# A change to a kernel

A Trainium2 kernel in Tile. Each change is traced through the code before it is run; then its result is given, and at the end why.

## The inputs

From the reference program:

~~~python
D_MODEL = 2048
BATCH = 1
SEQ = 256
DEPTH = 1
HEAD_DIM = 64
N_MIX_HEADS = D_MODEL // HEAD_DIM
A_HEADS = 3 * N_MIX_HEADS // 8
B_GROUPS = N_MIX_HEADS // 4
C_HEADS = N_MIX_HEADS - A_HEADS - B_GROUPS
A_WIDTH = A_HEADS * HEAD_DIM
B_WIDTH = B_GROUPS * HEAD_DIM
C_WIDTH = C_HEADS * HEAD_DIM
D_MIX = A_WIDTH + B_WIDTH + C_WIDTH
DILATED_PATTERNS = ((128, 1), (512, 4), (2048, 16))
BLOCK = 128
REL_BUCKETS = 32
REL_MAX_DISTANCE = 2048
CHUNK = 128
W_LORA = 64
A_LORA = 64
G_LORA = 256
C_LORA = W_LORA + A_LORA + G_LORA
C_IN_COLS = 3 * C_WIDTH + C_LORA
RWKV_GN_EPS = 64e-5
MEM_TOKENS = 256
MEM_HEADS = 4
MEM_HEAD_DIM = 128
MEM_INNER = MEM_HEADS * MEM_HEAD_DIM
D_FF = 5632
CONV_WIDTH = 3
IN_COLS = 3 * A_WIDTH + 2 * B_WIDTH + C_IN_COLS
NORM_EPS = 1e-6
NEG_INF = -1e30
kernel_name = 'hybrid_dilated_sgu_rwkv7_block'
_drawn_inputs = setup_inputs
def setup_inputs(seed: int = 0) -> dict:
    key = jax.random.key(seed)
    keys = jax.random.split(key, 40)
    counter = [0]
    def nxt():
        kk = keys[counter[0]]
        counter[0] += 1
        return kk
    def nrm(shape, scale=1.0):
        return scale * jax.random.normal(nxt(), shape, jnp.float32)
    def gain(shape):
        return 1.0 + nrm(shape, 0.1)
    L = DEPTH
    return {
        'x': nrm((BATCH, SEQ, D_MODEL)),
        'mem': nrm((BATCH, MEM_TOKENS, D_MODEL)),
        'rel_bias_table': nrm((REL_BUCKETS, A_HEADS), 0.5),
        'sandwich_gains': gain((L, 6, D_MODEL)),
        'mem_src_gain': gain((L, D_MODEL)),
        'w_in': nrm((L, D_MODEL, IN_COLS), D_MODEL ** -0.5),
        'w_out': nrm((L, D_MIX, D_MODEL), D_MIX ** -0.5),
        'attn_out_gain': gain((L, A_WIDTH)),
        'sgu_norm_gain': gain((L, B_WIDTH)),
        'sgu_w': nrm((L, B_GROUPS, CHUNK, CHUNK), CHUNK ** -0.5),
        'sgu_b': gain((L, B_GROUPS, CHUNK)),
        'sgu_out_gain': gain((L, B_WIDTH)),
        'rwkv_mu': jax.random.uniform(nxt(), (L, C_IN_COLS), jnp.float32),
        'rwkv_w0': nrm((L, C_WIDTH), 0.5),
        'rwkv_w_up': nrm((L, W_LORA, C_WIDTH), W_LORA ** -0.5),
        'rwkv_a0': nrm((L, C_WIDTH), 0.1),
        'rwkv_a_up': nrm((L, A_LORA, C_WIDTH), A_LORA ** -0.5),
        'rwkv_g_up': nrm((L, G_LORA, C_WIDTH), G_LORA ** -0.5),
        'rwkv_k_k': gain((L, C_WIDTH)),
        'rwkv_k_a': gain((L, C_WIDTH)),
        'rwkv_r_k': nrm((L, C_HEADS, HEAD_DIM), 0.1),
        'rwkv_ln_gain': gain((L, C_WIDTH)),
        'rwkv_ln_bias': nrm((L, C_WIDTH), 0.01),
        'mem_wq': nrm((L, D_MODEL, MEM_INNER), D_MODEL ** -0.5),
        'mem_wkv': nrm((L, D_MODEL, 2 * MEM_INNER), D_MODEL ** -0.5),
        'mem_wo': nrm((L, MEM_INNER, D_MODEL), MEM_INNER ** -0.5),
        'ffn_w_up': nrm((L, D_MODEL, 2 * D_FF), D_MODEL ** -0.5),
        'ffn_conv_w': nrm((L, CONV_WIDTH, 2 * D_FF), CONV_WIDTH ** -0.5),
        'ffn_conv_b': nrm((L, 2 * D_FF), 0.01),
        'ffn_w_down': nrm((L, D_FF, D_MODEL), D_FF ** -0.5),
    }
def setup_inputs(seed=0):
    import zlib
    import numpy as np
    out = dict(_drawn_inputs(seed))
    spreads = {}
    factors = {'rwkv_a0': 3.41, 'rwkv_k_k': 8.0, 'rwkv_ln_bias': 8.0, 'ffn_conv_b': 7.985}
    for name, (base, spread) in spreads.items():
        noise = np.random.default_rng([zlib.crc32(name.encode()), seed]).standard_normal(out[name].shape)
        drawn = base * np.exp(spread * noise) if base else spread * noise
        out[name] = jnp.asarray(drawn.astype(out[name].dtype))
    for name, factor in factors.items():
        out[name] = (out[name] * factor).astype(out[name].dtype)
    return out
~~~

## The kernel

This version passes the check below. Parts that the changes do not touch are left out, as marked.

~~~python
import math
from contextlib import ExitStack
import numpy as np
import concourse.bacc as bacc
import concourse.bass as bass
import concourse.tile as tile
from concourse import mybir
from concourse.bass_utils import run_bass_kernel_spmd
from concourse.masks import make_identity
F32 = mybir.dt.float32
F32R = mybir.dt.float32r
U32 = mybir.dt.uint32
AF = mybir.ActivationFunctionType
ALU = mybir.AluOpType
AX = mybir.AxisListType
PSUM = bass.MemoryType.PSUM
P = 128
D = 2048
S = 256
KT = D // P
A_HEADS = 12
A_W = 768
B_W = 512
C_W = 768
COL_Q, COL_K, COL_V = 0, 768, 1536
COL_BU, COL_BG = 2304, 2816
COL_C = 3328
COL_CR, COL_CK, COL_CV = COL_C, COL_C + 768, COL_C + 1536
COL_LO = COL_C + 2304
D_FF = 5632
FT = D_FF // P
KAPPA = math.exp(-0.5)
NEG = -1e30
REL_BUCKETS = 32
REL_MAX_DISTANCE = 2048
# ... lines 36 to 53 left out
    def __init__(self, per):
        self.per = per
        self.hi = []
        self.lo = []
    def h(self, k):
        return self.hi[k // self.per][:, k % self.per, :]
    def l(self, k):
        return self.lo[k // self.per][:, k % self.per, :]
class Concat:
    def __init__(self, parts):
        self.parts = parts
    def _at(self, k):
        for x, n in self.parts:
            if k < n:
                return x, k
            k -= n
    def h(self, k):
        x, i = self._at(k)
        return x.h(i)
    def l(self, k):
        x, i = self._at(k)
        return x.l(i)
AHEAD = 1500
RAW = 1024
RAW_BUFS = 4
UNIT = 2.6
SUBST = 3.0
TAIL = 3
PEC = 0.15
PE_ENGINE = mybir.EngineType.PE
WAIT = object()
class Lanes:
    def __init__(self, tc):
        self.tc = tc
        self.lanes = []
        self.t = 0.0
        self.last = None
    def add(self, gen):
        self.lanes.append([gen, self.t])
# ... lines 93 to 111 left out
    def advance(self, dt):
        self.t += dt
        for lane in list(self.lanes):
            while lane in self.lanes and lane[1] <= self.t and self.step(lane):
                pass
    def drain(self, until):
        while not until():
            n = 0
            for lane in sorted(self.lanes, key=lambda x: x[1])[:]:
                n += self.step(lane)
                if until():
                    return
            assert n or until(), ("lanes are stuck", [(l[0].gi_frame.f_lineno, l[0].gi_yieldfrom.gi_frame.f_lineno if l[0].gi_yieldfrom else 0) for l in self.lanes])
def hybrid_block(tc, a, out, dbg=None):
    nc = tc.nc
    dbg = dbg or {}
    with ExitStack() as ctx:
        cp = ctx.enter_context(tc.tile_pool(name="cp", bufs=1))
        wp = ctx.enter_context(tc.tile_pool(name="wp", bufs=1))
        hp = ctx.enter_context(tc.tile_pool(name="hp", bufs=1))
        dp = ctx.enter_context(tc.tile_pool(name="dp", bufs=1, space=bass.MemoryType.DRAM))
        pp = ctx.enter_context(tc.tile_pool(name="pp", bufs=1, space=PSUM))
        L = Lanes(tc)
        uid = [0]
        def nm(s):
            uid[0] += 1
            return f"{s}_{uid[0]}"
        def mk(pool, tag, bufs, shape=(P, 512), dt=F32):
            t = pool.tile(list(shape), dt, tag=tag, bufs=bufs, name=nm(tag))
            return t
        def view(t_, **kw):
            keys = " ".join(kw)
            return t_.rearrange(f"p ({keys}) -> p {keys}", **kw)
        def mmps():
            return mk(pp, "mm", 4)
        def auxp():
            return mk(pp, "auxp", 2)
        def auxq():
            return mk(pp, "auxq", 2)
        def small(n, tag="small", bufs=16):
            return mk(cp, tag, bufs, (P, 16))[:, :n]
        def dump(key, ap):
            if key in dbg:
                nc.sync.dma_start(dbg[key], ap)
        early = {}
        def raw_load(src, k0, nk, c0, nco, ahead=AHEAD):
            if (k0, nk, c0, nco) in early:
                return early.pop((k0, nk, c0, nco))
            raw = mk(wp, "raw", RAW_BUFS, (P, RAW))
            rv = raw[:, :nk * nco].rearrange("p (k c) -> p k c", k=nk)
            with tc.high_priority(offset=ahead):
                nc.sync.dma_start(rv, src[k0 * P:(k0 + nk) * P, c0:c0 + nco]
                                  .rearrange("(k p) c -> p k c", p=P))
            return rv
        def split(rv, nk, nco):
            hi = mk(wp, "hi", 3, (P, 1024), F32R)
            lo = mk(wp, "lo", 3, (P, 1024), F32R)
            hv = hi[:, :nk * nco].rearrange("p (k c) -> p k c", k=nk)
            lv = lo[:, :nk * nco].rearrange("p (k c) -> p k c", k=nk)
            with tc.high_priority(offset=AHEAD):
                nc.scalar.copy(hv, rv)
                with tc.issue_after(gcopy.ins):
                    nc.vector.tensor_tensor(lv, rv, hv.bitcast(F32), op=ALU.subtract)
            return hv, lv
        def units(src, kts, c0, nco):
            per_raw = RAW // nco
            per = 1024 // nco
            i = 0
            while i < len(kts):
# ... lines 181 to 188 left out
                i += n
        def wstat(src, c0, nco, X, kts=None):
            kts = kts or list(range(KT))
            nt = nco // P
# ... lines 193 to 207 left out
            return [p[:, :S] for p in ps]
        def xstat(src, kts, c0, nco, X, ps, first=True, last=True, tail=1):
            nk = len(kts)
            hold = []
# ... lines 212 to 232 left out
        def rstd_of(ss, n, mean, eps):
            t = small(n)
            nc.vector.tensor_scalar(t, ss, mean, eps, op0=ALU.mult, op1=ALU.add)
            return rsqrt(t, n)
        def rsqrt(t, n):
            r = small(n)
            last_pow[0] = nc.gpsimd.tensor_tensor(r, t, mhalf[:, :n], op=ALU.pow)
            return r
        def first_sums(part):
            s = small(1, "fs", 4)
            nc.vector.tensor_reduce(s, part[:, :3], axis=AX.X, op=ALU.add)
            nc.vector.tensor_scalar(s, s, 1.0 / D, 1e-6, op0=ALU.mult, op1=ALU.add)
            return s
        def row_rstd(part, s):
            t = small(1)
            nc.vector.scalar_tensor_tensor(t, part[:, 3:4], 1.0 / D, s, op0=ALU.mult, op1=ALU.add)
            return rsqrt(t, 1)
        def bcast_row(vec, new, eng=None):
            ts = []
            for c in range(vec.shape[0] // 512):
                t = new()
                (eng or nc.gpsimd).dma_start(t, vec[c * 512:(c + 1) * 512].partition_broadcast(P))
                ts.append(t)
            return ts
        def put_hi_lo(hi, lo, ps, scale=None):
            if scale is None:
                r = nc.scalar.copy(hi, ps)
                nc.vector.tensor_tensor(lo, ps, hi.bitcast(F32), op=ALU.subtract)
            else:
                r = nc.scalar.activation(hi, ps, AF.Copy, scale=scale)
                nc.vector.scalar_tensor_tensor(lo, ps, scale, hi.bitcast(F32), op0=ALU.mult,
                                               op1=ALU.subtract)
            return r
        def transposed(X, src, gcol, new):
            for j in range(KT // 2):
# ... lines 268 to 280 left out
                yield 1.5
        def row_factors(src, tmp, pins=(None,) * 4):
            r = mk(cp, "rs", 3, (P, 2))
            part = mk(cp, "rpart", 2, (P, 8))
# ... lines 285 to 294 left out
        def over_rows(r):
            ps = auxp()
            for t in range(2):
                nc.tensor.matmul(ps[:, t * P:(t + 1) * P], lhsT=r[:, t:t + 1].to_broadcast([P, P]), rhs=ident,
                                 start=True, stop=True)
            row = mk(cp, "rrow", 1, (P, S))
            nc.vector.tensor_copy(row, ps[:, :S])
            return row
        def load_rows(src, new, eng, second=None):
            r = [[], []]
            for c in range(4):
                if second and c == 1:
                    second()
                for t in range(2):
                    g = new()
                    eng.dma_start(g, src[t * P:(t + 1) * P, c * 512:(c + 1) * 512])
                    r[t].append(g)
            return r
        def hbuf():
            return mk(hp, "h", 16, dt=F32R)
        def hbuf32():
            return mk(hp, "h", 16)
# ... lines 317 to 319 left out
        sp = start.enter_context(tc.tile_pool(name="sp", bufs=1))
        grow = sp.tile([4 * KT, P], F32, name="grow")
# ... lines 322 to 324 left out
            def first_weights():
                early[0, 8, COL_LO, P] = raw_load(a["w_in"][0], 0, 8, COL_LO, P, 0)
            xt = load_rows(x2d, lambda: mk(sp, "x", 8), nc.sync, first_weights)
        mhalf = cp.tile([P, 24], F32, name="mhalf")
        nc.vector.memset(mhalf, -0.5)
        nc.scalar.activation(small(1), mhalf[:, :1], AF.Square)
        with tc.high_priority(offset=4 * AHEAD):
            ident = cp.tile([P, P], F32, name="ident")
            make_identity(nc, ident)
            gpar = cp.tile([P, 4 * KT], F32, name="gpar")
# ... lines 335 to 337 left out
        def gcol(n):
            return lambda k: gpar[:, n * KT + k:n * KT + k + 1]
# ... lines 340 to 346 left out
        blk = cp.tile([P, P], F32, name="blk")
# ... lines 348 to 350 left out
        cmask = cp.tile([P, 2, P], F32, name="cmask")
# ... lines 352 to 357 left out
        center = cp.tile([P, P], F32, name="center")
        nc.vector.scalar_tensor_tensor(center, blk, -1.0 / 64, ident, op0=ALU.mult, op1=ALU.add)
        NPR = 69
        prow = sp.tile([P, P], F32, name="prow")
# ... lines 362 to 372 left out
        par = cp.tile([P, NPR], F32, name="par")
        ps = auxp()
        nc.tensor.transpose(ps[:, :NPR], prow[:NPR, :], ident[:NPR, :NPR])
        nc.vector.tensor_copy(par, ps[:, :NPR])
        omu = cp.tile([P, 21], F32, name="omu")
        nc.vector.tensor_scalar(omu, par[:, 0:21], -1.0, 1.0, op0=ALU.mult, op1=ALU.add)
        oka = cp.tile([P, 6], F32, name="oka")
        nc.vector.tensor_scalar(oka, par[:, off["k_a"]:off["k_a"] + 6], -1.0, 1.0, op0=ALU.mult, op1=ALU.add)
        def pcol(key, i):
            return par[:, off[key] + i:off[key] + i + 1]
        tab = sp.tile([REL_BUCKETS, A_HEADS], F32, name="tab")
        nc.sync.dma_start(tab, a["rel_bias_table"])
        oneh = sp.tile([REL_BUCKETS, 384], F32, name="oneh")
        nc.sync.dma_start(oneh, a["c_onehot"])
        lnc = sp.tile([A_HEADS, 384], F32, name="lnc")
        nc.sync.dma_start(lnc, a["c_lncount"])
        ps = auxp()
        nc.tensor.matmul(ps[:A_HEADS, :384], lhsT=tab, rhs=oneh, start=True, stop=True)
        nc.vector.tensor_tensor(lnc, ps[:A_HEADS, :384], lnc, op=ALU.add)
        toep = dp.tile([A_HEADS, 384], F32, name="toep")
        nc.gpsimd.dma_start(toep, lnc)
        NF = 2 * FT
        cw = cp.tile([P, 4, NF], F32, name="cw")
        crow = sp.tile([P, 4, P], F32, name="crow")
        nc.sync.dma_start(crow[:NF, 0:3, :], a["ffn_conv_w"][0].rearrange("j (n p) -> n j p", p=P))
        nc.sync.dma_start(crow[:NF, 3, :], a["ffn_conv_b"][0].rearrange("(n p) -> n p", p=P))
        ps = auxp()
# ... lines 400 to 405 left out
        mp = mixer.enter_context(tc.tile_pool(name="mp", bufs=1))
        rstack = ExitStack()
        rp = rstack.enter_context(tc.tile_pool(name="rp", bufs=1))
        BN = rp.tile([P, 24, P], F32, name="BN")
        BR = rp.tile([P, 24, P], F32, name="BR")
# ... lines 411 to 414 left out
        def colt():
            return mk(mp, "col", 8)
        def et():
            return mk(rp, "et", 4)
        room = {"col": 8, "v": 3}
        def take(tag, n=1):
            L.drain(lambda: room[tag] >= n)
            room[tag] -= n
        def give(tag, n=1):
            room[tag] += n
        def ca():
            return mk(rp, "ca", 6)
        def nat():
            return mk(rp, "nat", 6)
        def s1():
            return mk(rp, "s1", 8, (P, 256))
        def k4():
            return mk(rp, "k4", 2, (P, 1024))
        def big():
            t = mk(rp, "ze", 1, (P, 3072))
            with tc.issue_after(first_pow.ins):
                nc.gpsimd.memset(t, 0.0)
            return t
        def vt():
            return mk(mp, "v", 3, (P, 516))
        def oct_():
            return mk(mp, "oc", 6, (P, 516))
        def ocr():
            return view(mk(mp, "oc", 6, (P, 516), F32R)[:, :512], k=2, t=S)
        def shifted(ps, dst, col):
            z = mk(mp, "z", 2, (P, S))
            nc.vector.tensor_tensor(z, ps, xrow, op=ALU.mult)
            nc.scalar.activation(dst, z, AF.Copy, scale=omu[:, col:col + 1])
            nc.vector.scalar_tensor_tensor(dst[:, 1:], z[:, :S - 1], par[:, col:col + 1], dst[:, 1:],
                                           op0=ALU.mult, op1=ALU.add)
        zl = rp.tile([P, S], F32, name="zl")
        zg = rp.tile([P, 2, S], F32, name="zg")
        lg = rp.tile([P, C_W], F32, name="lg")
# ... lines 453 to 459 left out
        def masked(dst, ps, w):
            n = dst.shape[1]
            nc.vector.copy_predicated(dst, msk[:, w:w + 1, :].to_broadcast([P, n, P]), view(ps, n=n, t=P))
        def decays():
            sgs, As = [], []
            for i in range(3):
# ... lines 466 to 469 left out
                A = ca()
# ... lines 471 to 485 left out
            for i in range(3):
                E = oct_()
# ... lines 488 to 501 left out
        def scores(ops, new):
            ps = [new(), new()]
            for n, (l, r, t0) in enumerate(ops):
                for e in range(2):
                    pr = slice(64 * e, 64 * e + 64)
                    nc.tensor.matmul(ps[e][:, n * P:(n + 1) * P], lhsT=l[pr, t0:t0 + P],
                                     rhs=r[pr, t0:t0 + P], start=True, stop=True)
            return ps
        def keys(i):
# ... lines 511 to 513 left out
            K = got["K", i]
# ... lines 515 to 531 left out
            F = et()
# ... lines 533 to 542 left out
            KK = ca()
# ... lines 544 to 557 left out
        def copy2(b, dst, src):
            if b % 2:
                nc.vector.tensor_copy(dst, src)
            else:
                nc.scalar.copy(dst, src)
        def inverse():
# ... lines 564 to 571 left out
            X = k4()
            nc.vector.transpose(X, Dg)
            T = k4()
            nc.scalar.copy(T, X)
            nc.gpsimd.memset(T[:, 0:1024:33], 1.0)
            ZE = big()
            ZE = view(ZE, l=24, t=P)
# ... lines 579 to 610 left out
            for g0 in (0, 3):
                G = {g: ZE[:, g * 4:g * 4 + 4, :] for g in range(g0, g0 + 3)}
# ... lines 613 to 630 left out
        def values(i):
# ... lines 632 to 634 left out
            K, R, KK = got["K", i], got["R", i], got["KK", i]
# ... lines 636 to 663 left out
            V = got["V", i]
# ... lines 665 to 679 left out
            nc.gpsimd.tensor_tensor(view(bt, c=2, d=256), view(bt, c=2, d=256),
                                    lb[:, None, :].to_broadcast([P, 2, 256]), op=ALU.add)
            yield 2.5
            give("v")
            got["prep", i] = (K, A, KK, R, Vn, bt, fac)
        ocT = Packed(2)
        for i in range(3):
            ocT.hi.append(None)
            ocT.lo.append(None)
        def state(i):
            while ("prep", i) not in got or "KM" not in got:
                yield WAIT
            K, A, KK, R, Vn, bt, fac = got["prep", i]
            KM = got["KM"][:, i]
            gu = ca()
            gu3 = view(gu, k=2, c=256)
            nc.gpsimd.dma_start(gu3, a["rwkv_g_up"][0][:, i * 256:(i + 1) * 256]
                                .rearrange("(k p) c -> p k c", p=P))
            hv, lv = ocr(), ocr()
            ocT.hi[i] = hv
            ocT.lo[i] = lv
            S0 = None
            for c in range(2):
                hc = i * 8 + c * 4
                ps = scores([(K, rh, q * S + c * P) for q in range(2) for rh in (KK, R)], auxq)
                for e in range(2):
                    nc.vector.copy_predicated(KM[:, e::2].rearrange("p h w t -> p h (w t)"),
                                              msk.rearrange("p w t -> p (w t)")[:, None, :]
                                              .to_broadcast([P, 2, 256]), view(ps[e], h=2, x=256))
                if c == 0:
                    KBn = et()
                    ps = auxq()
                    for q, src in ((0, K), (1, A)):
                        for t in range(2):
                            nc.tensor.transpose(ps[:, q * 256 + t * P:q * 256 + (t + 1) * P],
                                                src[:, t * S:t * S + P], ident)
                    nc.scalar.copy(KBn, ps)
                else:
                    give("col")
                yield 2.2
                ps = auxq()
                for q in range(2):
                    if c:
                        nc.tensor.matmul(ps[:, q * P:(q + 1) * P], lhsT=KK[:, q * S + P:q * S + S],
                                         rhs=S0[:, q * P:(q + 1) * P], start=True, stop=False)
                    for h in (2 * q, 2 * q + 1):
                        nc.tensor.matmul(ps[:, h * 64:(h + 1) * 64], lhsT=KM[:, h, 0, :],
                                         rhs=Vn[:, c * 256 + h * 64:c * 256 + (h + 1) * 64],
                                         start=(c == 0), stop=(c == 0 or h % 2 == 1))
                Rr = s1()
                nc.scalar.copy(Rr, ps[:, :256])
                yield 1.0
# ... lines 732 to 737 left out
                U = s1()
                nc.scalar.copy(U, ps[:, :256])
                yield 1.0
                S0n = None
                if c == 0:
                    ps = auxq()
                    for t in range(2):
                        o = ps[:, t * P:(t + 1) * P]
                        nc.tensor.matmul(o, lhsT=KBn[:, t * P:(t + 1) * P], rhs=Vn[:, t * P:(t + 1) * P],
                                         start=True, stop=False)
                        nc.tensor.matmul(o, lhsT=KBn[:, 256 + t * P:256 + (t + 1) * P],
                                         rhs=U[:, t * P:(t + 1) * P], start=False, stop=True)
                    S0n = s1()
                    for t in range(2):
                        nc.vector.scalar_tensor_tensor(S0n[:, t * P:(t + 1) * P], ps[:, t * P:(t + 1) * P],
                                                       fac[:, t:t + 1], blk, op0=ALU.mult, op1=ALU.mult)
                py = auxp()
                for q in range(2):
                    if c:
                        nc.tensor.matmul(py[:, q * P:(q + 1) * P], lhsT=R[:, q * S + P:q * S + S],
                                         rhs=S0[:, q * P:(q + 1) * P], start=True, stop=False)
                    for h in (2 * q, 2 * q + 1):
                        o = py[:, h * 64:(h + 1) * 64]
                        nc.tensor.matmul(o, lhsT=KM[:, h, 1, :],
                                         rhs=Vn[:, c * 256 + h * 64:c * 256 + (h + 1) * 64],
                                         start=(c == 0), stop=False)
                        nc.tensor.matmul(o, lhsT=BR[:, hc + h, :], rhs=U[:, h * 64:(h + 1) * 64],
                                         start=False, stop=(c == 0 or h % 2 == 1))
                S0 = S0n
                L.add(outputs(i, c, py, bt, gu3, hv, lv))
                if c:
                    give("col")
                yield 0.5
        def outputs(i, c, py, bt, gu3, hv, lv):
            yc = s1()
            var = small(4, "smq", 8)
            for h in range(4):
                s = slice(h * 64, (h + 1) * 64)
                nc.scalar.activation(yc[:, s], py[:, s], AF.Square, accum_out=var[:, h:h + 1])
            nc.vector.tensor_scalar(var, var, 1.0 / 64, 64e-5, op0=ALU.mult, op1=ALU.add)
            rs = small(4, "smq", 8)
            nc.gpsimd.tensor_tensor(rs, var, mhalf[:, :4], op=ALU.pow)
            for h in range(4):
                s = slice(h * 64, (h + 1) * 64)
                nc.vector.scalar_tensor_tensor(yc[:, s], py[:, s], rs[:, h:h + 1],
                                               lg[:, i * 256 + h * 64:i * 256 + (h + 1) * 64],
# ... lines 784 to 786 left out
            while "zg" not in got:
                yield WAIT
            pg = auxp()
            for k in range(2):
                nc.tensor.matmul(pg[:, :256], lhsT=zg[:, k, c * P:(c + 1) * P], rhs=gu3[:, k, :],
                                 start=(k == 0), stop=(k == 1))
            nc.vector.tensor_tensor(yc, yc, pg[:, :256], op=ALU.mult)
            yield 2.0
            ps = auxp()
            for t in range(2):
                nc.tensor.transpose(ps[:, t * P:(t + 1) * P], yc[:, t * P:(t + 1) * P], ident)
            pv = ps[:, :256].rearrange("p (k t) -> p k t", k=2)
            cs = slice(c * P, (c + 1) * P)
            put_hi_lo(hv[:, :, cs], lv[:, :, cs], pv)
            got["oc", i, c] = True
        def chain(*gens):
            for g in gens:
                yield from g
        ps = wstat(w_in, COL_LO, P, hT)
# ... lines 806 to 809 left out
        for i in range(3):
            L.add(state(i))
        for key, col, mucol, new in (("K", COL_CK, 6, colt), ("R", COL_CR, 0, colt),
                                     ("V", COL_CV, 12, lambda: vt()[:, :512])):
            for i in range(3):
                take("v" if key == "V" else "col")
                g = new()
                ps = wstat(w_in, col + i * 256, 2 * P, hT)
                gv = view(g, k=2, t=S)
                for t in range(2):
                    shifted(ps[t], gv[:, t, :], mucol + 2 * i + t)
                got[key, i] = g
        ps = wstat(w_in, COL_LO + P, 2 * P, hT)
        for t in range(2):
            shifted(ps[t], zg[:, t, :], 19 + t)
        nc.scalar.activation(zg, zg, AF.Sigmoid)
        got["zg"] = True
        take("v", 2)
        vA = [vt(), vt()]
        pv_ = [mmps(), mmps()]
        xstat(w_in, list(range(KT)), COL_V, 512, hT, pv_)
        for t in range(2):
            nc.scalar.activation(vA[t][:, :512], pv_[t], AF.Copy, scale=rx[:, t:t + 1])
        take("v")
        vB = vt()
        pv_ = [mmps(), mmps()]
        xstat(w_in, list(range(KT)), COL_V + 512, 256, hT, pv_)
        for t in range(2):
            nc.scalar.activation(vB[:, t * 256:(t + 1) * 256], pv_[t][:, :256], AF.Copy, scale=rx[:, t:t + 1])
        def vhead(b, h):
            if h < 8:
                return vA[b][:, h * 64:(h + 1) * 64]
            return vB[:, b * 256 + (h - 8) * 64:b * 256 + (h - 7) * 64]
        oaT = Packed(2)
        obT = Packed(2)
        def attention():
            asq = small(6, "asq", 1)
            oas = []
            b12 = view(mk(rp, "ze", 1, (P, 3072)), h=A_HEADS, x=256)
            base = toep[0:1, 0:1]
            nc.gpsimd.dma_start(b12, bass.AP(tensor=base.tensor, offset=base.offset,
                                             ap=[[1, P], [384, A_HEADS], [1, 256]]))
            yield 3.0
            for j in range(3):
                while ("k", j) not in got:
                    yield WAIT
                qT, kT = got["q", j], got["k", j]
                po = auxq()
                ov = view(po, b=2, h=4, d=64)
                den = small(8, "den", 2)
                bt = b12[:, 4 * j:4 * j + 4, :]
                for e0 in (0, 2):
                    c0 = (e0 // 2) * S
                    pss, scs, pts = [auxp(), auxp()], [], []
                    for q0, k1 in ((0, P), (P, S)):
                        for e in range(2):
                            pr = slice(64 * e, 64 * e + 64)
                            nc.tensor.matmul(pss[e][:, q0:q0 + k1], lhsT=qT[pr, c0 + q0:c0 + q0 + P],
                                             rhs=kT[pr, c0:c0 + k1], start=True, stop=True)
                    nmx = small(4)
                    for e in range(2):
                        sc = et()
                        nc.vector.tensor_tensor(sc[:, 0:128], pss[e][:, 0:128], bt[:, e0 + e, 128:256], op=ALU.add)
                        nc.vector.tensor_tensor(sc[:, 128:384], pss[e][:, 128:384], bt[:, e0 + e, :], op=ALU.add)
                        nc.vector.tensor_reduce(nmx[:, 2 * e:2 * e + 1], sc[:, 0:128], axis=AX.X, op=ALU.max,
                                                negate=True)
                        nc.vector.tensor_reduce(nmx[:, 2 * e + 1:2 * e + 2], sc[:, 128:384], axis=AX.X,
                                                op=ALU.max, negate=True)
                        nc.scalar.activation(sc[:, 0:128], sc[:, 0:128], AF.Exp, bias=nmx[:, 2 * e:2 * e + 1],
                                             accum_out=den[:, e0 + e:e0 + e + 1])
                        nc.scalar.activation(sc[:, 128:384], sc[:, 128:384], AF.Exp,
                                             bias=nmx[:, 2 * e + 1:2 * e + 2],
                                             accum_out=den[:, 4 + e0 + e:5 + e0 + e])
                        scs.append(sc)
                    yield 4.5
                    for sc in scs:
                        pt = auxp()
                        for b in range(3):
                            nc.tensor.transpose(pt[:, b * P:(b + 1) * P], sc[:, b * P:(b + 1) * P], ident)
                        pT = et()
                        nc.vector.tensor_copy(pT[:, :384], pt[:, :384])
                        pts.append(pT)
                    yield 2.0
                    for e in range(e0, e0 + 2):
                        h, pT = 4 * j + e, pts[e - e0]
                        nc.tensor.matmul(ov[:, 0, e, :], lhsT=pT[:, 0:P], rhs=vhead(0, h),
                                         start=True, stop=True)
                        nc.tensor.matmul(ov[:, 1, e, :], lhsT=pT[:, P:2 * P], rhs=vhead(0, h),
                                         start=True, stop=False)
                        nc.tensor.matmul(ov[:, 1, e, :], lhsT=pT[:, 2 * P:3 * P], rhs=vhead(1, h),
                                         start=False, stop=True)
                give("col", 2)
                rden = small(8)
                nc.vector.reciprocal(rden, den)
                oa = ca()
                nc.vector.tensor_tensor(view(oa, q=8, d=64), view(po, q=8, d=64),
                                        rden.unsqueeze(2).to_broadcast([P, 8, 64]), op=ALU.mult)
                for b in range(2):
                    junk = et()
                    nc.scalar.activation(junk[:, :256], oa[:, b * 256:(b + 1) * 256], AF.Square,
                                         accum_out=asq[:, b * 3 + j:b * 3 + j + 1])
                oas.append(oa)
                yield 2.0
            atot = small(2)
            nc.vector.tensor_reduce(atot, asq.rearrange("p (b j) -> p b j", b=2), axis=AX.X, op=ALU.add)
            ars = rstd_of(atot, 2, 1.0 / A_W, 1e-6)
            for oa in oas:
                for b in range(2):
                    o = oa[:, b * 256:(b + 1) * 256]
                    nc.vector.tensor_scalar(o, o, ars[:, b:b + 1], None, op0=ALU.mult)
            yield 2.5
            for j in range(3):
                ps = auxp()
                pv = view(ps, k=2, t=S)
                for b in range(2):
                    for k in range(2):
                        nc.tensor.transpose(pv[:, k, b * P:(b + 1) * P],
                                            oas[j][:, b * 256 + k * P:b * 256 + (k + 1) * P], ident)
                hv = view(hbuf(), k=2, t=S)
                lv = view(hbuf(), k=2, t=S)
                for k in range(2):
                    bi = [z[:, k, :].rearrange("p (b i) -> p b i", b=2) for z in (hv, lv, pv)]
                    put_hi_lo(bi[0], bi[1], bi[2][:, :, ::-1], scale=pcol("ag", 2 * j + k))
                oaT.hi.append(hv)
                oaT.lo.append(lv)
                yield 2.0
            got["oa"] = True
        def gating():
            WT = []
            wsrc = a["sgu_w"][0].rearrange("g i j -> i g j")
            for q in range(2):
                wn = nat()
                nc.gpsimd.dma_start(view(wn, g=4, j=P), wsrc[:, q * 4:(q + 1) * 4, :])
                nc.gpsimd.affine_select(view(wn, g=4, j=P), view(wn, g=4, j=P), pattern=[[0, 4], [-1, P]],
                                        compare_op=ALU.is_ge, fill=0.0, base=0, channel_multiplier=1)
                yield 4.0
                ps = auxq()
                for g in range(4):
                    nc.tensor.transpose(ps[:, g * P:(g + 1) * P], wn[:, g * P:(g + 1) * P], ident)
                wt = nat()
                nc.scalar.copy(wt, ps)
                WT.append(view(wt, g=4, i=P))
                yield 2.0
            sgain = ca()
            nc.gpsimd.dma_start(sgain, a["sgu_norm_gain"][0].partition_broadcast(P))
            while "Bg" not in got:
                yield WAIT
            gl = got["Bg"]
            for t in range(2):
                g = gl[t]
                st = small(6)
                nc.vector.bn_stats(st, g)
                mv = small(2)
                nc.vector.bn_aggr(mv, st)
                rs = rstd_of(mv[:, 1:2], 1, 1.0, 1e-6)
                nc.vector.tensor_scalar(g, g, mv[:, 0:1], rs, op0=ALU.subtract, op1=ALU.mult)
                nc.vector.tensor_tensor(g, g, sgain, op=ALU.mult)
                yield 4.0
            pms = []
            for t in range(2):
                pm = auxq()
                for g in range(8):
                    nc.tensor.matmul(pm[:, g * 64:(g + 1) * 64], lhsT=WT[g // 4][:, g % 4, :],
                                     rhs=gl[t][:, g * 64:(g + 1) * 64], start=True, stop=True)
                mx_ = et()
                nc.vector.tensor_tensor(view(mx_, g=8, d=64), view(pm, g=8, d=64),
                                        par[:, off["sb"]:off["sb"] + 8].unsqueeze(2).to_broadcast([P, 8, 64]),
                                        op=ALU.add)
                pms.append(mx_)
# ... lines 979 to 981 left out
            for t in range(2):
                mx_ = pms[t]
                nc.vector.tensor_tensor(mx_, mx_, got["Bu"][t], op=ALU.mult)
                bsq = small(1)
                junk = et()
                nc.scalar.activation(junk, mx_, AF.Square, accum_out=bsq)
                rs = rstd_of(bsq, 1, 1.0 / B_W, 1e-6)
                nc.vector.tensor_scalar(mx_, mx_, rs, None, op0=ALU.mult)
                yield 3.5
            while "w_in" not in got:
                yield WAIT
            for j in range(2):
                ps = auxq()
                pv = view(ps, k=2, t=S)
                for t in range(2):
                    for k in range(2):
                        nc.tensor.transpose(pv[:, k, t * P:(t + 1) * P],
                                            pms[t][:, (2 * j + k) * P:(2 * j + k + 1) * P], ident)
                hv = view(hbuf(), k=2, t=S)
                lv = view(hbuf(), k=2, t=S)
                for k in range(2):
                    put_hi_lo(hv[:, k, :], lv[:, k, :], pv[:, k, :], scale=pcol("sg", 2 * j + k))
                obT.hi.append(hv)
                obT.lo.append(lv)
                yield 2.0
            got["ob"] = True
# ... lines 1008 to 1021 left out
        def gate(key, col):
            L.drain(lambda: "KM" in got)
            z2 = k4()
            pz = [mmps(), mmps()]
            xstat(w_in, list(range(KT)), col, 512, hT, pz)
            z = []
            for t in range(2):
                g = z2[:, t * 512:(t + 1) * 512]
                nc.scalar.activation(g, pz[t], AF.Gelu_apprx_tanh, scale=rx[:, t:t + 1])
                z.append(g)
            got[key] = z
        def state_done():
            return all(("oc", i, 1) in got for i in range(3))
        def after_state(gen):
            while not state_done():
                yield WAIT
            yield from gen
# ... lines 1039 to 1048 left out
        def memory(mrows):
            got["rm"] = rm = row_factors(mrows, xtmp)
            yield 5.0
            got["mrow"] = over_rows(rm)
            yield from transposed(mT, mrows, gcol(3), lambda: mk(xp, "mT", 16, dt=F32R))
        def mix_out(take):
# ... lines 1055 to 1057 left out
            for c in range(2):
                ps = [mmps(), mmps()]
                xstat(w_out, [10, 11, 12, 13, 14, 15], c * 512, 512, oT, ps, last=False)
                pss.append(ps)
            L.drain(lambda: "oa" in got)
            for c in range(2):
                xstat(w_out, [0, 1, 2, 3, 4, 5], c * 512, 512, oT, pss[c], first=False, last=False)
            L.drain(lambda: "ob" in got)
            rstack.close()
            res = right.enter_context(tc.tile_pool(name="res", bufs=1, side="right"))
            xp = right2.enter_context(tc.tile_pool(name="xp", bufs=1, side="right"))
            mrows = load_rows(a["mem"][0], lambda: mk(res, "row", 8), nc.gpsimd)
            gb1 = bcast_row(gains[1], lambda: mk(xp, "gb", 8))
            L.add(memory(mrows))
            for c in range(2):
                xstat(w_out, [6, 7, 8, 9], c * 512, 512, oT, pss[c], first=False)
                take(c, pss[c])
            for c in range(2, 4):
                ps = [mmps(), mmps()]
                xstat(w_out, list(range(16)), c * 512, 512, oT, ps, tail=TAIL if c == 3 else 1)
                take(c, ps)
            L.drain(lambda: not L.lanes)
        def post_norm(ps_of, gbf, xinf, ygn, tmp):
            part = [small(4, "part", 4), small(4, "part", 4)]
            yg = [[None] * 4, [None] * 4]
            s3 = [None, None]
            def take(c, ps):
                if c == 3:
                    with tc.high_priority(offset=2 * AHEAD):
                        return take_(c, ps)
                take_(c, ps)
            def take_(c, ps):
                for t in range(2):
                    nc.scalar.activation(tmp(), ps[t], AF.Square, accum_out=part[t][:, c:c + 1])
                    y = ygn()
                    nc.vector.tensor_tensor(y, ps[t], gbf()[c], op=ALU.mult)
                    yg[t][c] = y
                    if c == 2:
                        s3[t] = first_sums(part[t])
# ... lines 1097 to 1101 left out
        def finish(part, s3, yg, xin):
            rs = [row_rstd(part[t], s3[t]) for t in range(2)]
            for t in range(2):
                for c in range(4):
                    if c == 3:
                        nc.scalar.activation(yg[t][c], yg[t][c], AF.Copy, scale=rs[t])
                        nc.gpsimd.tensor_tensor(yg[t][c], yg[t][c], xin[t][c], op=ALU.add)
                    else:
                        nc.vector.scalar_tensor_tensor(yg[t][c], yg[t][c], rs[t], xin[t][c], op0=ALU.mult,
                                                       op1=ALU.add)
# ... lines 1112 to 1115 left out
        def xtmp():
            return mk(xp, "tmp", 4)
# ... lines 1118 to 1191 left out
        def att_out(take):
            for c in range(4):
                ps = [mmps(), mmps()]
                xstat(wo, list(range(4)), c * 512, 512, xoT, ps, tail=TAIL if c == 3 else 1)
                take(c, ps)
# ... lines 1197 to 1209 left out
        fp = ffn.enter_context(tc.tile_pool(name="fp", bufs=1))
        w_up = a["ffn_w_up"][0]
        w_dn = a["ffn_w_down"][0]
        def conv(ps, dst, n):
            z = mk(fp, "z", 4, (P, S))
            nc.vector.tensor_tensor(z, ps, x2row, op=ALU.mult)
            nc.scalar.activation(dst, z, AF.Identity, bias=cw[:, 3, n:n + 1], scale=cw[:, 2, n:n + 1])
            nc.vector.scalar_tensor_tensor(dst[:, 1:], z[:, :S - 1], cw[:, 1, n:n + 1], dst[:, 1:],
                                           op0=ALU.mult, op1=ALU.add)
            nc.vector.scalar_tensor_tensor(dst[:, 2:], z[:, :S - 2], cw[:, 0, n:n + 1], dst[:, 2:],
                                           op0=ALU.mult, op1=ALU.add)
# ... lines 1221 to 1239 left out
        def down(take):
            for c in range(4):
                ps = [mmps(), mmps()]
                xstat(w_dn, list(range(FT)), c * 512, 512, hid, ps, tail=TAIL if c == 3 else 1)
                take(c, ps)
# ... lines 1245 to 1250 left out
_INS = ("x", "mem", "rel_bias_table", "sandwich_gains", "mem_src_gain", "w_in", "w_out", "attn_out_gain",
# ... lines 1252 to 1254 left out
def kernel(**inputs):
    arrays = {k: np.ascontiguousarray(inputs[k]) for k in _INS}
    arrays["c_onehot"], arrays["c_lncount"] = rel_constants()
    nc = bacc.Bacc("TRN2", target_bir_lowering=False, num_devices=1)
    aps = {k: nc.dram_tensor(f"in_{k}_dram", v.shape, mybir.dt.from_np(v.dtype), kind="ExternalInput").ap()
           for k, v in arrays.items()}
    out = nc.dram_tensor("out_0_dram", arrays["x"].shape, F32, kind="ExternalOutput").ap()
    with tile.TileContext(nc) as tc:
        hybrid_block(tc, aps, out)
    feeds = {f"in_{k}_dram": v for k, v in arrays.items()}
    r = run_bass_kernel_spmd(nc, [feeds], core_ids=[0])
    return r.results[0]["out_0_dram"]
~~~

## The check

Each version is built for the chip and then run in the instruction-level simulator with its race detector on. The run must end, and the outputs must be finite and agree with the reference within bounds. A version can fail by a data race, a semaphore race, a deadlock, NaN or inf, wrong values, a read of memory that it has not written, or a refusal by the build. The simulator fills memory that was never written with NaN and refuses most reads of bytes that still belong to an earlier tile. Tile gives a tile its slot at its first write; tiles of one tag take their slots in the order in which the code first writes them, while other ready work may be reordered; a deadlock over slots is found when the kernel is built.

## Change 1, to the kernel above

~~~diff
--- before.py
+++ after.py
@@ -843,8 +843,8 @@
         oaT = Packed(2)
         obT = Packed(2)
         def attention():
-            asq = small(6, "asq", 1)
             oas = []
+            asq = None
             b12 = view(mk(rp, "ze", 1, (P, 3072)), h=A_HEADS, x=256)
             base = toep[0:1, 0:1]
             nc.gpsimd.dma_start(b12, bass.AP(tensor=base.tensor, offset=base.offset,
@@ -855,7 +855,6 @@
                     yield WAIT
                 qT, kT = got["q", j], got["k", j]
                 po = auxq()
-                ov = view(po, b=2, h=4, d=64)
                 den = small(8, "den", 2)
                 bt = b12[:, 4 * j:4 * j + 4, :]
                 for e0 in (0, 2):
@@ -881,7 +880,13 @@
                                              bias=nmx[:, 2 * e + 1:2 * e + 2],
                                              accum_out=den[:, 4 + e0 + e:5 + e0 + e])
                         scs.append(sc)
-                    yield 4.5
+                    rden = small(8)
+                    nc.vector.reciprocal(rden, den)
+                    for e, sc in enumerate(scs):
+                        for b, w in ((0, slice(0, 128)), (1, slice(128, 384))):
+                            nc.vector.tensor_scalar(sc[:, w], sc[:, w], rden[:, 4 * b + e0 + e:4 * b + e0 + e + 1],
+                                                    None, op0=ALU.mult)
+                    yield 5.0
                     for sc in scs:
                         pt = auxp()
                         for b in range(3):
@@ -890,49 +895,51 @@
                         nc.vector.tensor_copy(pT[:, :384], pt[:, :384])
                         pts.append(pT)
                     yield 2.0
-                    for e in range(e0, e0 + 2):
-                        h, pT = 4 * j + e, pts[e - e0]
-                        nc.tensor.matmul(ov[:, 0, e, :], lhsT=pT[:, 0:P], rhs=vhead(0, h),
-                                         start=True, stop=True)
-                        nc.tensor.matmul(ov[:, 1, e, :], lhsT=pT[:, P:2 * P], rhs=vhead(0, h),
-                                         start=True, stop=False)
-                        nc.tensor.matmul(ov[:, 1, e, :], lhsT=pT[:, 2 * P:3 * P], rhs=vhead(1, h),
-                                         start=False, stop=True)
+                    for b, w in ((0, slice(0, S)), (1, slice(P, S))):
+                        for e in range(2):
+                            nc.tensor.matmul(po[64 * e:64 * e + 64, c0 + w.start:c0 + w.stop],
+                                             lhsT=vhead(b, 4 * j + e0 + e),
+                                             rhs=pts[e][:, b * S:b * S + w.stop - w.start],
+                                             start=(b == 0), stop=(b == 1))
                 give("col", 2)
-                rden = small(8)
-                nc.vector.reciprocal(rden, den)
                 oa = ca()
-                nc.vector.tensor_tensor(view(oa, q=8, d=64), view(po, q=8, d=64),
-                                        rden.unsqueeze(2).to_broadcast([P, 8, 64]), op=ALU.mult)
-                for b in range(2):
-                    junk = et()
-                    nc.scalar.activation(junk[:, :256], oa[:, b * 256:(b + 1) * 256], AF.Square,
-                                         accum_out=asq[:, b * 3 + j:b * 3 + j + 1])
+                nc.vector.tensor_copy(oa, po)
+                sq = et()
+                nc.scalar.activation(sq, po, AF.Square)
+                if asq is None:
+                    asq = s1()
+                    nc.gpsimd.tensor_tensor(asq, sq[:, :S], sq[:, S:], op=ALU.add)
+                else:
+                    for k in range(2):
+                        nc.gpsimd.tensor_tensor(asq, asq, sq[:, k * S:(k + 1) * S], op=ALU.add)
                 oas.append(oa)
-                yield 2.0
+                yield 3.0
+            ps = auxp()
+            for b in range(2):
+                nc.tensor.matmul(ps[:, b:b + 1], lhsT=asq[:, b * P:(b + 1) * P], rhs=cmask[:, 1, P - 1:P],
+                                 start=True, stop=True)
             atot = small(2)
-            nc.vector.tensor_reduce(atot, asq.rearrange("p (b j) -> p b j", b=2), axis=AX.X, op=ALU.add)
+            nc.vector.tensor_copy(atot, ps[:, :2])
             ars = rstd_of(atot, 2, 1.0 / A_W, 1e-6)
-            for oa in oas:
-                for b in range(2):
-                    o = oa[:, b * 256:(b + 1) * 256]
-                    nc.vector.tensor_scalar(o, o, ars[:, b:b + 1], None, op0=ALU.mult)
-            yield 2.5
-            for j in range(3):
-                ps = auxp()
-                pv = view(ps, k=2, t=S)
-                for b in range(2):
-                    for k in range(2):
-                        nc.tensor.transpose(pv[:, k, b * P:(b + 1) * P],
-                                            oas[j][:, b * 256 + k * P:b * 256 + (k + 1) * P], ident)
+            yield 1.5
+            ps = auxp()
+            for b in range(2):
+                nc.tensor.matmul(ps[:, b * P:(b + 1) * P], lhsT=ars[:, b:b + 1].to_broadcast([P, P]), rhs=ident,
+                                 start=True, stop=True)
+            row = s1()
+            nc.vector.tensor_copy(row, ps[:, :S])
+            for j, oa in enumerate(oas):
+                ov = view(oa, k=2, t=S)
+                (nc.gpsimd if j == 2 else nc.vector).tensor_tensor(
+                    ov, ov, row[:, None, :].to_broadcast([P, 2, S]), op=ALU.mult)
                 hv = view(hbuf(), k=2, t=S)
                 lv = view(hbuf(), k=2, t=S)
                 for k in range(2):
-                    bi = [z[:, k, :].rearrange("p (b i) -> p b i", b=2) for z in (hv, lv, pv)]
+                    bi = [z[:, k, :].rearrange("p (b i) -> p b i", b=2) for z in (hv, lv, ov)]
                     put_hi_lo(bi[0], bi[1], bi[2][:, :, ::-1], scale=pcol("ag", 2 * j + k))
                 oaT.hi.append(hv)
                 oaT.lo.append(lv)
-                yield 2.0
+            yield 2.0
             got["oa"] = True
         def gating():
             WT = []
~~~

### Trace

1. The hunks, in order.
- Hunk 1: `asq = small(6, "asq", 1)` is removed; `asq = None`.
- Hunk 2: the view `ov` of `po` (tag "auxq", PSUM) is removed.
- Hunk 3: inside the `e0` loop, new `rden = small(8)`, `nc.vector.reciprocal(rden, den)`, four `tensor_scalar` on `sc` (tag "et"); the yield goes from 4.5 to 5.0.
- Hunk 4a: the PV matmuls write `po[64*e:64*e+64, c0+w.start:c0+w.stop]`, with `vhead` as `lhsT` and `pts[e]` as `rhs`.
- Hunk 4b: the reciprocal after the loop is removed; `oa` (tag "ca") is a copy of `po`; `sq` (tag "et"); `asq` (tag "s1") is summed on GpSimd.
- Hunk 4c: two "auxp" tiles; column sums against `cmask[:, 1, P-1:P]`; `atot`, `ars`; `row` (tag "s1").
- Hunk 4d: the transposes are removed; `oa` is scaled by `row`; `put_hi_lo` reads SBUF; one yield stands after the loop.

2. Hunk 3, the moved read of `den`. Who writes its eight columns before the first read?
`den = small(8, "den", 2)` is made once per `j`: a new tile of shape (P, 16), sliced to 8 columns of fp32. Its only writers are the two Exp activations:
`accum_out=den[:, e0 + e:e0 + e + 1]` and `accum_out=den[:, 4 + e0 + e:5 + e0 + e]`.
- j=0, e0=0, e=0: columns 0 and 4.
- j=0, e0=0, e=1: columns 1 and 5.
- j=0, e0=2, e=0: columns 2 and 6.
- j=0, e0=2, e=1: columns 3 and 7.

The old code ran `nc.vector.reciprocal(rden, den)` after the `e0` loop, with all eight columns written. The new line has the indentation of `nmx = small(4)`, so it runs inside the `e0` loop, after the `e` loop.

3. The first trip, j=0, e0=0. The reciprocal takes `den` whole, columns 0 to 7, bytes 0 to 31 of each of 128 partitions. Written so far: columns 0, 1, 4, 5. Columns 2, 3, 6, 7 (bytes 8 to 15 and 24 to 31) have no writer before this read. No memset of `den` is printed. The tag "den" has two slots, and its only printed use is this line. At j=0 the bytes were either never written or belong to whichever earlier tile held that address.
Can the scheduler move the e0=2 activations ahead? They write columns that the reciprocal, earlier in the code, reads. That is a write after a read, and Tile places them behind it. The read of unwritten columns therefore happens on every schedule.

4. The other trips. At j=0, e0=2 all eight columns are written and the read is clean. At j=1, e0=0 the second slot is in the same state as in step 3. At j=2, e0=0 the tile reuses a slot whose columns 2, 3, 6, 7 still belong to the `den` of j=0 or j=1, which is the read the simulator refuses.

5. Would the bad columns reach the result? The scalars are `rden[:, 4*b + e0 + e]`: for e0=0 columns 0, 4, 1, 5; for e0=2 columns 2, 6, 3, 7 of a fresh `rden`. Only valid columns are used. The fault is the read itself. The operands of `tensor_scalar` are SBUF fp32 with a [P, 1] pointer scalar, all starting at partition 0, so they are legal for VectorE.

6. Hunk 4a, shapes. `lhsT = vhead(...)` is [128 keys, 64], so the output has 64 partitions, at start 0 or 64. For b=0, `w = slice(0, 256)`: `rhs = pts[e][:, 0:256]`, output columns c0 to c0+256. For b=1, `w = slice(128, 256)`: `rhs = pts[e][:, 256:384]`, output columns c0+128 to c0+256. `pT[:, :384]` is written, so both reads are inside it. Block 0 of `pT` is keys 0 by queries 0, block 1 keys 0 by queries 1, block 2 keys 1 by queries 1, which matches the old pairing with `vhead(0, h)` and `vhead(1, h)`. The Trainium skill, page "TensorE: Matmul & The Clock Gate", allows output start partitions 0, 32, 64, 96, the start being the column tile.

7. Does one group's `start=True` clear the other's bits? The order for e0=0 is (b0,e0), (b0,e1), (b1,e0), (b1,e1). The Trainium skill, page "PSUM — Partial Sum Buffer", states that a first matmul clears the bits of the bank only on the quadrants it writes, and that groups in different quadrants are independent. e=0 writes quadrants 0 and 1, e=1 quadrants 2 and 3, so the b=1 matmuls find their bits set and add. At e0=2 (c0=256) the start clears bits over columns 0 to 255 but leaves the finished data. The page warns about writes from different row tiles; all four matmuls contract over partitions 0 to 127, one row tile. All 128 by 512 elements of `po` get written. Whether the builder accepts a stop matmul covering half of the started region is not settled by the printed lines.

8. Hunk 4b. `tensor_copy(oa, po)` on VectorE and the Square on ScalarE read the same bank; Tile serializes two engines on one tensor's bank. GpSimd touches only `sq` and `asq` in SBUF. `asq` is first written from `sq[:, :S] + sq[:, S:]` before any read. The chain of GpSimd adds works on each core's own partitions, outside any critical section.

9. Slots. Tag "et" has 4: two `sc`, two `pT`, then `sq` after the `sc` tiles are released by their transposes; the old code took two `junk` tiles there. Tag "s1" has 8 slots and gains `asq` and `row`. `asq` now stays live across the `WAIT` for `("k", j)`. Lines of `state`, `outputs` and `values` are left out, so no count is formed here. No new tag is added.

10. Hunk 4c. The sum over 128 partitions needs `cmask[:, 1, 127]` to be all ones. The lines that fill `cmask` are left out. `ps[:, 0:2]` is written before `atot` copies it. The broadcast matmul gives `ps[m, b*P+n] = ars[n, b]`, so `row` is indexed by the same query position as the columns of `oa`.

11. Hunk 4d. `ov[:, k, :]` holds heads 4j+2k and 4j+2k+1 on the partitions, features 256j+128k onward, which matches `pcol("ag", 2*j + k)`. The reversal `[:, :, ::-1]` now applies to an SBUF source with step −1 along the free dimension. The removed transposes carried the order from `oa` to `hv`; Tile now draws it from the write of `ov` to the reads in `put_hi_lo`.

12. Weighing. The certain fault is in step 3: at j=0, e0=0 the reciprocal reads four columns of `den` that no instruction has written under that name, on every schedule, and again at j=1 and at j=2 over an earlier tile's bytes. It comes before every other changed instruction at run time. A build refusal (steps 7, 9) or wrong sums (step 10) would rest on unseen lines and rank below. The reciprocal is forecast to stop the run as a read of unwritten or stale memory; a report of NaN in `rden` is the second possibility.

Verdict before the run: it reads memory that it has not written, or goes out of bounds (chance of passing: 6 in 100).

### Result

The version read memory that it had not written, or went out of bounds.

~~~text
RuntimeError: Attempt to read data for sbuf tensor den_529_3218 (id: 405) accessed memory that's partially uninitialized
~~~

## Trying a fix

Step 3 of the trace found this fault. The message's partially uninitialized tensor `den_529_3218` is the `den` tile, and `nc.vector.reciprocal(rden, den)` reads all eight columns after one `e0` trip has written only four. A repair can read just that trip's two column pairs, keeping the normalisation before the transposes.

~~~diff
--- before.py
+++ after.py
@@ -882,5 +882,7 @@
                         scs.append(sc)
                     rden = small(8)
-                    nc.vector.reciprocal(rden, den)
+                    for b in range(2):
+                        nc.vector.reciprocal(rden[:, 4 * b + e0:4 * b + e0 + 2],
+                                             den[:, 4 * b + e0:4 * b + e0 + 2])
                     for e, sc in enumerate(scs):
                         for b, w in ((0, slice(0, 128)), (1, slice(128, 384))):
~~~

For `e0` = 0 the slices are columns 0 to 1 and 4 to 5, for `e0` = 2 columns 2 to 3 and 6 to 7: exactly what the Exp activations have written and what the four `tensor_scalar` lines use. No tile is added. What the first fault may hide is the longer hold on tag "s1" by `asq`, and the unseen filling of `cmask`, whose column 127 must be all ones. Both look likely to hold, so a pass is expected. Chance of passing: 84 in 100.

The patched version passed the check.

The run confirms that with two sliced reciprocals per `e0` trip the fault is gone, and that it hid no wrong sum that the check finds; the patched version was not run on a chip. It could not have hidden a slot deadlock on "s1", as the try supposed: such a deadlock is found when the kernel is built, and the failing version had been built before the simulator stopped it. The patch cures the fault, since each read covers columns already written. By the code it changes no value that is used. It gives up no part of the change, at the cost of a second small reciprocal per trip. No other printed place needs mending. What was said of the filling of `cmask` is a guess at left-out lines, and no hunk was tested alone.

## Why change 1 failed

The deciding rule comes from the message: a VectorE read such as this reciprocal's over partly unwritten bytes is refused, even if the results computed from those bytes are discarded. Before the change, the reciprocal's place after the `e0` loop protected it, because both trips had by then written all of `den`.

By the code only the checker objects: reciprocals of the unwritten columns land in `rden` columns that no `tensor_scalar` of that trip reads. A chip run: not run.

The trace in hindsight. Steps 2 and 3 decided it, and they hold. Step 9 formed no count for "s1", and step 10 left the contents of `cmask` open, both for left-out lines. Step 7 left open whether the builder accepts a stop matmul over half the started region. The failing version reached the simulator, so the build accepted that matmul and found no slot deadlock. The patched version keeps the `cmask` sum and the PV matmuls and passes, so those doubts close for this check. Step 12's second possibility, a NaN report in `rden`, did not occur.

To carry over. When a whole-tile read is moved inside a loop whose trips each write only some columns of that tile, list the columns written before the read on the first trip and compare them with the columns the read covers, including those whose results go unused.
